# A change to a kernel

A Trainium2 kernel in Tile. Each change is traced through the code before it is run; then its result is given, and at the end why.

## The inputs

From the reference program:

~~~python
D_MODEL = 2048
BATCH = 1
SEQ = 512
DEPTH = 1
MEM_LEN = 256
EPS = 1e-6
NEG = -1e30
BIG = 1e30
NSA_HEADS = 8
NSA_KV_HEADS = 2
NSA_GROUP = NSA_HEADS // NSA_KV_HEADS
NSA_DK = 128
NSA_DV = 128
CMP_LEN = 32
CMP_STRIDE = 16
CMP_HIDDEN = 256
SEL_BLOCK = 64
SEL_TOP = 16
WINDOW = 512
NSA_QBLOCK = 64
GLA_HEADS = 4
GLA_DK = 128
GLA_DV = 256
GLA_GATE_RANK = 16
GLA_GATE_NORM = 16.0
GLA_CHUNK = 64
D_MIX = NSA_HEADS * NSA_DV + GLA_HEADS * GLA_DV
MEM_HEADS = 4
MEM_DH = 128
D_FF = -(-8 * D_MODEL // (3 * 256)) * 256
IN_SIZES = (
    NSA_HEADS * NSA_DK,
    NSA_KV_HEADS * NSA_DK, NSA_KV_HEADS * NSA_DV,
    NSA_KV_HEADS * NSA_DK, NSA_KV_HEADS * NSA_DV,
    NSA_KV_HEADS * NSA_DK, NSA_KV_HEADS * NSA_DV,
    3 * NSA_HEADS,
    GLA_HEADS * GLA_DK, GLA_HEADS * GLA_DK,
    GLA_HEADS * GLA_DV,
    GLA_GATE_RANK,
    GLA_HEADS * GLA_DV,
)
D_IN = sum(IN_SIZES)
kernel_name = 'hymba_nsa_gla_alibi_memory_block'
~~~

The reference program's inputs, by name, type and shape:

~~~text
x: float32 [1, 512, 2048]
mem: float32 [1, 256, 2048]
g_mix: float32 [1, 2048]
w_in: float32 [1, 2048, 5672]
b_nsa_gate: float32 [1, 24]
g_q: float32 [1, 128]
g_kc: float32 [1, 128]
g_ks: float32 [1, 128]
g_kw: float32 [1, 128]
pe_k: float32 [1, 32, 128]
pe_v: float32 [1, 32, 128]
w_ck1: float32 [1, 4096, 256]
w_ck2: float32 [1, 256, 128]
w_cv1: float32 [1, 4096, 256]
w_cv2: float32 [1, 256, 128]
g_nsa_out: float32 [1, 128]
w_gk2: float32 [1, 16, 512]
b_gk: float32 [1, 512]
g_gla_out: float32 [1, 256]
w_out: float32 [1, 2048, 2048]
g_cross: float32 [1, 2048]
g_mem: float32 [1, 2048]
w_cq: float32 [1, 2048, 512]
w_ck: float32 [1, 2048, 512]
w_cv: float32 [1, 2048, 512]
g_cq: float32 [1, 128]
g_ck: float32 [1, 128]
w_co: float32 [1, 512, 2048]
g_ffn: float32 [1, 2048]
w_gu: float32 [1, 2048, 11264]
w_down: float32 [1, 5632, 2048]
~~~

## The kernel

This version passes the check below. Parts that the changes do not touch are left out, as marked.

~~~python
import math
from contextlib import ExitStack
import numpy as np
import concourse.bass as bass
import concourse.tile as tile
from concourse import mybir
from concourse._compat import with_exitstack
F32 = mybir.dt.float32
F32R = mybir.dt.float32r
U32 = mybir.dt.uint32
AF = mybir.ActivationFunctionType
OP = mybir.AluOpType
AX = mybir.AxisListType
T = 512
D = 2048
KT = D // 128
MEM = 256
NT = T // 128
D_FF = 5632
NF = D_FF // 128
KP = KT // 2
NB = D_FF // 512
AHEAD = 150
EVICT = 170
NK = NF // 2
NH = 8
GH = 4
GATE_NORM = 16.0
EPS = 1e-6
HEAD_SCALE = 128.0 ** -0.5
LEVELS = (64, 32, 16, 8, 4, 2, 1)
UM = {s: 128 + 128 * n for n, s in enumerate(LEVELS)}
POFF = (0, 128, 384, 768)
PTB = 1
MIX_ORDER = (0, 1, 4, 5, 2, 3, 8, 9, 10, 11, 12, 6, 13, 14, 15, 7)
IN_ORDER = (1, 2, 8, 3, 9, 4, 10, 5, 11, 6, 12, 7, 13)
TOFF = (0, 512, 896, 1152)
W_SUM, W_NORM, W_LEVEL = 3, 2, 2
LAG = 3
SUMS = ((80, 190, 16), (222, 268, 4), (298, 311, 2), (323, 388, 10))
LATE_SUMS = 12
SV = {}
# ... lines 43 to 48 left out
NSV = _n
@with_exitstack
def hybrid_block(ctx: ExitStack, tc: tile.TileContext, x_t, mem_t, sv, cmat, umask, w_a, w_r67, w_v, w_vg, w_v3,
                 w_vsw, w_gk2, w_c1, w_c2, w_out, w_cq, w_ck, w_cv, w_co, w_gu, w_down, y_t):
    nc = tc.nc
    V, S, G, PE = nc.vector, nc.scalar, nc.gpsimd, nc.tensor
    const = ctx.enter_context(tc.tile_pool(name="const", bufs=1))
    held = ExitStack()
    pool_b = held.enter_context(tc.tile_pool(name="sbb", bufs=1))
    first = ExitStack()
    pool = first.enter_context(tc.tile_pool(name="sba", bufs=1, side="right"))
    LATE = {"X", "P", "PH", "PL", "Q", "n", "e", "st", "ss", "sm", "mn", "cf"}
    dram = ctx.enter_context(tc.tile_pool(name="dram", bufs=8, space=bass.MemoryType.DRAM))
    psp = ctx.enter_context(tc.tile_pool(name="ps", bufs=1, space=bass.MemoryType.PSUM))
    def sb(shape, tag, bufs, dt=F32):
        return (pool_b if tag in LATE else pool).tile(shape, dt, name=tag, tag=tag, bufs=bufs)
    def small(tag, bufs):
        return sb([128, 32], tag, bufs)
    def triple(tag):
        return small(tag, 2)[:, :3 * NT].rearrange("p (a i) -> p a i", i=NT)
    for tag, n, bufs in (("wh", 1024, 3), ("wl", 1024, 3), ("w", 1024, 2)):
        sb([128, n], tag, bufs, F32 if tag == "w" else F32R)
    def bank(tag):
        return psp.tile([128, 512], F32, name=tag, tag=tag, bufs={"mm": 3, "s": 2, "t": 2, "o": 1}[tag])
    BUFS = {"X": 32, "KV": 12, "M": 4, "Q": 4, "st": 4, "e": 2, "q1": 2, "n": 3, "on": 3, "rs": 1, "ss": 1}
    def row(tag, dt=F32):
        return sb([128, 512], tag, BUFS[tag], dt)
    last_mm = [None]
    def mm(*args, **kw):
        last_mm[0] = PE.matmul(*args, **kw)
    class Flows:
        def __init__(self):
            self.now, self.live, self.marks = 0, [], []
        def start(self, gen):
            f = [0, gen]
            self.live.append(f)
            self.step(f)
        def step(self, f):
            try:
                f[0] = self.now + next(f[1])
            except StopIteration:
                self.live.remove(f)
        def tick(self):
            self.now += 1
            while self.marks and self.marks[0][0] <= self.now:
                self.marks.pop(0)[1]()
            for f in list(self.live):
                if f[0] <= self.now:
                    self.step(f)
        def until(self, ready):
            while not ready():
                self.tick()
        def drain(self):
            self.until(lambda: not self.live)
    flows = Flows()
    td = [dram.tile([128, 2048], F32, name="td", tag="td", bufs=NK) for kp in range(NK)]
    def add_quarters(j, accumulate):
        dst = [td[i % NK][:, 1024 * (i // NK):1024 * (i // NK) + 1024] for i in (j, j - NK)]
        def go():
            if accumulate:
                i = G.dma_start(dst[0], dst[1] if j >= NK else w_down[1, j], accum_op=OP.add, max_dma_last_dim=2048)
            else:
                i = G.dma_start(dst[0], w_down[0 if j >= NK else 3, j % NK])
            tc.add_manual_dep(i.ins, last_mm[0].ins.name,
                              mybir.DependencyInfo(mybir.DependencyClass.Sync, mybir.DependencyReason.DATA),
                              reason="in its turn")
        return go
# ... lines 116 to 118 left out
    def split(hi, lo, src, gain=None):
        if gain is None:
            return S.copy(hi, src), V.tensor_sub(lo, src, hi)
        return (S.activation(hi, src, AF.Copy, scale=gain),
                V.scalar_tensor_tensor(lo, src, gain, hi, op0=OP.mult, op1=OP.subtract))
    last_cast = [None]
    def split_row(src, gain=None, tag="X"):
        pair = row(tag, F32R), row(tag, F32R)
        last_cast[0] = split(*pair, src, gain)[0]
        return pair
    class Weights:
        def __init__(self, src, cols, cut=1024, ahead=400, raws=(), step=1024):
            self.src, self.cols, self.cut, self.step, self.raws, self.parts = src, cols, cut, step, raws, []
            self.done = False
            if ahead:
                with tc.high_priority(offset=ahead):
                    while len(self.parts) * cut < cols:
                        self.load()
# ... lines 137 to 149 left out
        def __call__(self, a, n):
            if a // self.cut == len(self.parts):
                self.load()
            hi, lo = self.parts[a // self.cut]
            c = a % self.cut
            return hi[:, c:c + n], lo[:, c:c + n]
    def mm3(ps, lhs, rhs, start, stop, again=False):
        mm(ps, lhs[0], rhs[0], start=start, stop=False, skip_group_check=again)
        mm(ps, lhs[0], rhs[1], start=False, stop=False, skip_group_check=again)
        mm(ps, lhs[1], rhs[0], start=False, stop=stop, skip_group_check=again)
    def part(pair, a, n):
        return pair[0][:, a:a + n], pair[1][:, a:a + n]
    held_vecs = const.tile([128, 192], F32, name="vecs")
    vecs = held_vecs[:, :NSV]
    ident = const.tile([128, 128], F32, name="ident")
    cm = pool.tile([128, 640], F32, name="cm")
    nc.sync.dma_start(vecs, sv)
    S.preload_act_table_set("natural_log_exp_and_others")
    ones_r = pool.tile([128, 128], F32R, name="ones_r")
    dist, cdist = cm[:, 0:512], cm[:, 512:640]
    def vec(name, i=0, p=slice(0, 128)):
        a = SV[name][0] + i
        return vecs[p, a:a + 1]
    eps, one = vec("eps"), vec("one")
    ones = pool.tile([128, 64], F32, name="ones")
# ... lines 175 to 185 left out
    def inv_rms(dst, src, n, tmp):
        S.activation(dst, src, AF.Ln, bias=eps, scale=1.0 / n)
        S.activation(dst, dst, AF.Exp, scale=-0.5)
        S.activation(tmp, dst, AF.Square)
        V.scalar_tensor_tensor(tmp, src, n * EPS, tmp, op0=OP.add, op1=OP.mult)
        V.tensor_scalar(tmp, tmp, -0.5 / n, 1.5, op0=OP.mult, op1=OP.add)
        V.tensor_mul(dst, dst, tmp)
    def column_sums(sq, cols=T, tag="n", ps="s", wait=1, ahead=0):
        hi, lo = row(tag, F32R)[:, :cols], row(tag, F32R)[:, :cols]
        with tc.high_priority(offset=ahead):
            split(hi, lo, sq)
        yield wait
        ps = bank(ps)[:, :cols]
        mm(ps, ones_r, hi, start=True, stop=False)
        mm(ps, ones_r, lo, start=False, stop=True)
        return ps
    def token_norm(ss, n, cols=T):
        rs = row("rs")[:, :cols]
        ps = yield from column_sums(ss, cols, ahead=200)
        inv_rms(rs, ps, n, row("n")[:, :cols])
        return rs
    def token_norm_col(ss, n, tiles, more=None):
        ps = bank("s")
        for i in range(tiles):
            mm(ps[:, i:i + 1], ss[:, 128 * i:128 * i + 128], one, start=True, stop=more is None)
            if more is not None:
                mm(ps[:, i:i + 1], more[:, 128 * i:128 * i + 128], one, start=False, stop=True)
        rc = const.tile([128, 8], F32, name="rc", tag="rc", bufs=4)[:, :tiles]
        inv_rms(rc, ps[:, :tiles], n, const.tile([128, 32], F32, name="rt", tag="rt", bufs=1)[:, :tiles])
        return rc
# ... lines 216 to 221 left out
        sq = row("n")[:, :cols]
# ... lines 223 to 231 left out
    def wide(dt=F32):
        return sb([128, 544], "KS", 4, dt)
    def project(w, src, cols=T, m=128):
        ps = bank("mm")
        for kt in range(len(src)):
            mm3(ps[:m, :cols], w(m * kt, m), src[kt], start=kt == 0, stop=kt == len(src) - 1)
            if kt % (2 * T // cols) == 1:
                flows.tick()
        return ps[:m, :cols]
    def natural(src, lhs, cols, n, before=None, after=None, tags=("mm", "mm", "o", "mm"), fine=False):
        acc = [bank(tags[i]) for i in range(n)]
        for kq in range(4):
# ... lines 244 to 258 left out
    def natural_end(acc, a, b, r, dst):
        out = []
        for i, t in enumerate(acc):
            d = dst(i)
            out.append(d)
            if isinstance(d, tuple):
                split(*d, t[:, a:b], r[:, i:i + 1])
            else:
                S.activation(d, t[:, a:b], AF.Copy, scale=r[:, i:i + 1])
        return out
    def spill(t):
        d = dram.tile([128, 512], F32, name="spill")
        G.dma_start(d, t)
        return d
    xg = []
    ss = row("ss")
    first_x = []
    def load_x(kt):
        xr = row("st")
        with tc.high_priority(offset=0 if kt < 4 else 40 if kt < 8 else 100):
# ... lines 279 to 286 left out
        sq = row("n")
        with tc.high_priority(offset=200 if kt == KT - 1 else -20 if kt < 4 else 0):
            S.activation(sq, xr, AF.Square)
            V.tensor_add(ss, ss, sq)
    def x_ahead(kq):
        while kq and len(xg) < min(4 * kq + 4, KT):
            load_x(len(xg))
        if kq == 3:
            flows.start(x_norm())
    def x_lhs(kt, i):
        if kt == len(xg):
            load_x(kt)
        return part(xg[kt], 128 * i, 128)
    norm = {}
    def x_norm():
        norm["row"] = yield from token_norm(ss, D)
        norm["col"] = token_norm_col(ss, D, NT)
# ... lines 304 to 309 left out
    rc2 = small("rc2", 1)[:, :NT]
# ... lines 311 to 317 left out
    gates = pool.tile([128, NT, 24], F32, name="gates")
    def in_tile(n):
        return project(Weights(w_a[n], 2048), xg)
# ... lines 321 to 332 left out
        S.activation(gates, gates, AF.Exp, scale=-1.0)
        V.tensor_scalar(gates, gates, 1.0, None, op0=OP.add)
# ... lines 335 to 351 left out
    fold = pool.tile([128, 64], F32, name="fold")
# ... lines 353 to 355 left out
    def steps(t, *dims):
        return type(t)(t.tensor, t.offset, [t.ap[0], *dims])
    def block(j):
        a = 128 * (j // 2) if j % 2 else 256 + 128 * (j // 2)
        return slice(a, a + 128)
# ... lines 361 to 366 left out
        S.activation(t1, pz, AF.Abs, bias=b)
        S.activation(t1, t1, AF.Exp, scale=-1.0)
        S.activation(t1, t1, AF.Ln, bias=one)
        la = row("q1")
        V.tensor_scalar(la, pz, b, 0.0, op0=OP.add, op1=OP.min)
# ... lines 372 to 382 left out
        at = sb([128, 1280], "P", 2)
        G.memset(at[:, :512], 0.0)
        diag = at[:, :512].rearrange("p (j i) -> p j i", i=128)
        def place(s, ps):
            if s == 0:
                m = um[0][:, 0:128][:, None, :].to_broadcast([128, NT, 128])
                V.copy_predicated(diag, m, ps.rearrange("p (j i) -> p j i", i=128))
                return
            c = UM[s]
            k = 64 // s
            m = um[c // 512][:, c % 512:c % 512 + 128].rearrange("p (u n s) -> p u n s", u=2, s=s)
            V.copy_predicated(steps(at, (256 + s, 2), (128, 2), (2 * s, k), (1, s)),
                              m[:, :, None].to_broadcast([128, 2, 2, k, s]),
                              steps(ps, (s, 2), (128, 2), (2 * s, k), (1, s)))
# ... lines 397 to 402 left out
        def level(s, ex):
            def v(t):
                return t.rearrange("p (n t s) -> p n t s", t=2, s=s)
            V.tensor_mul(v(ex)[:, :, 0], v(k)[:, :, 0], v(ex)[:, :, 0])
            if s == 256:
                for a, b in ((256, 384), (384, 256)):
                    V.tensor_mul(ex[:, a:a + 128], q[:, b:b + 128], ex[:, a:a + 128])
            else:
                V.tensor_mul(v(ex)[:, :, 1], v(q)[:, :, 0 if s == 128 else 1], v(ex)[:, :, 1])
            return ex
# ... lines 413 to 461 left out
        before = None
# ... lines 463 to 489 left out
        sq, s1 = row("on"), row("on")
# ... lines 491 to 527 left out
    def compress_unit(acc, which, lu, halves):
        w = Weights(w_c1[which, lu], 2048)
        for l in range(8):
            c = 128 * (l % 4)
            hi, lo = w(256 * l, 256)
            both = (acc[:, :256], halves[l // 4][:, c:c + 128], hi)
            high = (acc[:64, :256], halves[l // 4][:, c:c + 64], lo)
            first, last = lu == 0 and l == 0, lu == 3 and l == 7
            for i, m in enumerate((both, high) if first else (high, both)):
                mm(*m, start=first and i == 0, stop=last and i == 1)
            if l % 4 == 3:
                flows.tick()
# ... lines 540 to 546 left out
        S.activation(h1, pre, AF.Exp, scale=-1.0)
        V.tensor_scalar(h1, h1, 1.0, None, op0=OP.add)
# ... lines 549 to 558 left out
    def short_rows(n):
        us = []
        for kv in range(2):
            ps = in_tile(n + kv)
            u = row("KV")
            V.tensor_mul(u, ps, rs)
            us.append(u)
        return us
# ... lines 567 to 569 left out
    vc = pool.tile([96, 256], F32R, name="vc")
    done = set()
    def finish(gen, name):
        yield from gen
        done.add(name)
# ... lines 575 to 612 left out
    def nsa_head(h, ps):
# ... lines 614 to 617 left out
        sq = row("n")
# ... lines 619 to 629 left out
        V.tensor_scalar(sl, sl, slope, None, op0=OP.mult)
# ... lines 631 to 637 left out
        def coefficients(b):
            V.reciprocal(cf[:, b, :], sm[:, b, :])
            V.tensor_mul(cf[:, b, :], cf[:, b, :], gates[:, :, 3 * h + b])
        pc, pc3 = sb([128, NT, 32], "pc", 1), sb([128, NT, 3, 32], "pc3", 1)
        def visible(i, s):
            V.scalar_tensor_tensor(pc[:, i], cdist[:, 32 * i:32 * i + 32], sl[:, i:i + 1], s, op0=OP.mult, op1=OP.add)
        def weigh_blocks():
            V.tensor_reduce(mn[:, 0, :], pc, axis=AX.X, op=OP.min)
            V.tensor_sub(pc, mn[:, 0, :][:, :, None].to_broadcast([128, NT, 32]), pc)
            V.tensor_mul(pc, pc, sc[:, :, None].to_broadcast([128, NT, 32]))
            S.activation(pc, pc, AF.Exp)
            V.reduce_sum(sm[:, 0, :], pc, axis=AX.X)
            coefficients(0)
            V.tensor_mul(pc3, pc[:, :, None, :].to_broadcast([128, NT, 3, 32]),
                         cf[:, 0, :][:, :, None, None].to_broadcast([128, NT, 3, 32]))
        ps_ = []
        def scale(b):
            coefficients(1 + b)
            for i in range(NT):
                n = 128 * (i + 1)
                pi = ps_[b][:, POFF[i]:POFF[i] + n]
                V.tensor_scalar(pi, pi, cf[:, 1 + b, i:i + 1], None, op0=OP.mult)
# ... lines 660 to 694 left out
        for b in range(2):
            pt = sb([128, 1280], "PH", PTB, F32R), sb([128, 1280], "PL", PTB, F32R)
            def turn(j):
                n = 128 * (NT - j)
                tp = bank("t")
                for i in range(j, NT):
                    PE.transpose(tp[:, 128 * (i - j):128 * (i - j) + 128],
                                 ps_[b][:, POFF[i] + 128 * j:POFF[i] + 128 * j + 128], ident)
                split(*part(pt, TOFF[j], n), tp[:, :n])
            def weigh(j):
                n = 128 * (NT - j)
                mm3(o[:, 128 * j:], part(vsw[j], 256 * b + 128 * kv, 128), part(pt, TOFF[j], n),
                    start=False, stop=b == 1 and j == NT - 1)
# ... lines 708 to 720 left out
        sq = row("on")
# ... lines 722 to 735 left out
    def swish_gate(m, ps):
        t = row("st")
        G.dma_start(t, mix[8 + m])
        r1, e = row("q1"), row("st")
        V.tensor_mul(r1, ps, rs)
        S.activation(e, r1, AF.Exp, scale=-1.0)
        S.activation(e, e, AF.Ln, bias=one)
        S.activation(e, e, AF.Exp, scale=-1.0)
        V.tensor_mul(r1, r1, e)
        V.tensor_mul(t, t, r1)
        mix[8 + m] = spill(t) if m < 6 else t
# ... lines 747 to 772 left out
    ss = row("ss")
    x1g, x1d = [], []
    mem = {"k": [], "v": []}
    def load_mem(kt, hi, lo, raw, squares):
        t = row(raw)
        (nc.sync if squares else G).dma_start(t, mem_t[:, MEM * kt:MEM * kt + 512])
# ... lines 779 to 785 left out
        sq = row("n" if kt else "rs")
        S.activation(sq, t, AF.Square)
        if kt:
            V.tensor_add(mem["ss"], mem["ss"], sq)
# ... lines 790 to 808 left out
    def mem_norm():
        s = mem["ss"][:, :MEM]
        V.tensor_add(s, s, mem["ss"][:, MEM:])
        yield 1
        mem["col"] = token_norm_col(s, D, 2)
# ... lines 814 to 817 left out
        ss, f, tmp = [small(t, 2)[:, :8] for t in ("sm", "mn", "cf")]
# ... lines 819 to 843 left out
    def project_keys():
        flows.start(mem_norm())
        acc_k = [bank("t"), bank("t")]
        for kq in range(4):
            w = Weights(w_ck[kq], 2048)
            for k in range(4):
                kt = 4 * kq + k
                for i in range(2):
                    mm3(acc_k[i], part(mem["k"][kt], 128 * i, 128), w(512 * k, 512), start=kt == 0, stop=kt == KT - 1)
                flows.tick()
        flows.start(mem_keys(acc_k))
# ... lines 855 to 862 left out
    for m in range(KT):
        ps = begun[m] if m < 2 else project(Weights(w_out[m], 2048), mixp)
        added = V.tensor_add(xs[m], ps, xs[m])
        if m % 2 == 0:
            x1d.append(dram.tile([128, 1024], F32, name="x1", tag="x1", bufs=KP))
# ... lines 868 to 875 left out
        if 2 <= m < 10:
            with tc.issue_after(squared.ins), tc.issue_after(added.ins), tc.issue_after(x_in.ins):
                place_mem(m - 2)
        if m == 10:
            project_keys()
    rc = []
    def cross_norm(ss):
        yield 1
        r = token_norm_col(ss, D, NT)
        r2 = const.tile([128, 8], F32, name="rc", tag="rc", bufs=4)[:, :4]
        V.tensor_mul(r2, r, r)
        rc.extend((r, r2))
    flows.start(cross_norm(ss))
    oc = []
    def cross_head(h, ps, wait):
# ... lines 891 to 894 left out
        sq = row("n")
        S.activation(sq, ps, AF.Square)
        yield 3
        pn = bank("s")
        for i in range(NT):
            mm(pn[:, i:i + 1], sq[:, 128 * i:128 * i + 128], one, start=True, stop=True)
        cf = triple("cf")
        sc, tmp, v = cf[:, 0], cf[:, 1], cf[:, 2]
# ... lines 903 to 907 left out
        for a in range(2):
            yield 1
            s = bank("s")
            for i in range(2):
                mm3(s[:, MEM * i:MEM * i + MEM], part(q, 128 * (2 * a + i), 128), part(ckp, MEM * h, MEM),
                    start=True, stop=True)
            p = row("e")
            two = slice(2 * a, 2 * a + 2)
            V.tensor_reduce(mn[:, 0, two], s.rearrange("p (i n) -> p i n", i=2), axis=AX.X, op=OP.max, negate=True)
            V.tensor_mul(mn[:, 0, two], mn[:, 0, two], sc[:, two])
            for i in range(2):
                j = 2 * a + i
                S.activation(p[:, MEM * i:MEM * i + MEM], s[:, MEM * i:MEM * i + MEM], AF.Exp,
                             bias=mn[:, 0, j:j + 1], scale=sc[:, j:j + 1], accum_out=sm[:, 0, j:j + 1])
            V.reciprocal(mn[:, 1, two], sm[:, 0, two])
            for i in range(2):
                j = 2 * a + i
                pi = p[:, MEM * i:MEM * i + MEM]
                V.tensor_scalar(pi, pi, mn[:, 1, j:j + 1], None, op0=OP.mult)
            halves.append(p)
        yield 3
# ... lines 929 to 942 left out
    sb([128, 24], "pad", 1)
    first.close()
    pool1 = ctx.enter_context(tc.tile_pool(name="sb1", bufs=1, side="right", reuse_waits="tile"))
    BUFS2 = {"T2": 8, "raw": 3, "qh": 5, "ql": 4, "PA": 16, "PB": 16, "C": 8, "hT": 1}
    COLS2 = {"raw": 2048, "qh": 1024, "ql": 1024, "PB": 1280}
    def sb1(tag, dt=F32):
        return pool1.tile([128, COLS2.get(tag, 512)], dt, name=tag, tag=tag, bufs=BUFS2[tag])
    for tag in ("T2", "raw", "qh", "ql"):
        sb1(tag)
    pool1.tile([128, 24], F32, name="pad")
    done_split = [None]
    def split_cols(raw, a, n):
        hi, lo = sb1("qh", F32R), sb1("ql", F32R)
        done_split[0] = split(hi[:, :n], lo[:, :n], raw[:, a:a + n])
        return hi, lo
    def wide_weights(src, ahead, queue):
        with tc.high_priority(offset=ahead):
            raw = sb1("raw")
            w = []
            for a in (0, 1024):
                queue.dma_start(raw[:, a:a + 1024], src[:, a:a + 1024])
                w.append(split_cols(raw, a, 1024))
        return lambda a, n: part(w[a // 1024], a % 1024, n)
    def behind(splits, h, wait=0):
        with tc.issue_after(splits[0].ins), tc.issue_after(splits[1].ins):
            flows.start(cross_head(h, qs[h], wait))
    def mem_again(n):
        with tc.high_priority(offset=150):
            load_mem(2 * n, row("X", F32R), row("X", F32R), "st", False)
    ws = [wide_weights(w_cq[h], 400, G) for h in (2, 3)]
    behind(done_split[0], 0)
    behind(done_split[0], 1, 4)
    qs.append(project(ws[0], x1g))
    wv = []
    def value_weights(j):
        with tc.high_priority(offset=150):
            if j % 2 == 0:
                wv.append(sb1("raw"))
            raw, a = wv[j // 2], 1024 * (j % 2)
            nc.sync.dma_start(raw[:, a:a + 1024], w_cv[j // 2, :, a:a + 1024])
            return split_cols(raw, a, 1024)
    halves = [value_weights(0)]
    behind(done_split[0], 2, 3)
    qs.append(project(ws[1], x1g))
    mem_again(0)
    with tc.issue_after(mem["split"][0].ins), tc.issue_after(mem["split"][1].ins):
        halves.append(value_weights(1))
    behind(mem["split"], 3)
    acc_v = [bank("mm"), bank("mm")]
    for j in range(8):
# ... lines 993 to 996 left out
        order = [(k, i) for k in range(2) for i in range(2)]
        for k, i in order if j < 7 else sorted(order, key=lambda o: o[1]):
            kt = 2 * j + k
            mm3(acc_v[i], part(mem["v"][kt], 128 * i, 128), part(halves[j], 512 * k, 512),
                start=kt == 0, stop=kt == KT - 1)
        flows.tick()
        flows.tick()
    cv = natural_end(acc_v, 0, 512, mem["col"], lambda i: row("st"))
    def co_part(ps, w, m, hs):
        for h in hs:
            mm3(ps, part(w, 256 * h + 128 * (m % 2), 128), oc[h], start=h == 0, stop=h == 3)
    both_raw = {}
    def raw_pair(p):
        both_raw[p] = raw = sb1("raw")
        if p < KP:
            nc.sync.dma_start(raw[:, :1024], w_co[p])
        if 0 <= p - LAG < KP:
            nc.sync.dma_start(raw[:, 1024:1536], w_gu[0, p - LAG, :, 1536:2048])
            nc.sync.dma_start(raw[:, 1536:2048], w_gu[0, p - LAG, :, 0:512])
    def co_weights(p, ahead=60):
        with tc.high_priority(offset=ahead):
            raw_pair(p)
            return split_cols(both_raw[p], 0, 1024)
# ... lines 1020 to 1033 left out
    pool2 = ctx.enter_context(tc.tile_pool(name="sb2", bufs=1, reuse_waits="tile"))
    def sb2(tag, dt=F32):
        return pool2.tile([128, COLS2.get(tag, 512)], dt, name=tag, tag=tag, bufs=BUFS2[tag])
    for tag in ("C", "hT", "PA", "PB"):
        sb2(tag)
    x1 = []
    for g in x1d:
        if len(x1) < 8:
            for c in (0, 512):
                t = sb2("PA")
                G.dma_start(t, g[:, c:c + 512])
                x1.append(t)
        else:
            t = sb2("PB")
            G.dma_start(t[:, :1024], g)
            x1 += [t[:, c:c + 512] for c in (0, 512)]
    for m in range(4):
        co_part(ps4[m], ws[m // 2], m, (3,))
    ss, ssd = sb2("hT"), dram.tile([128, 512], F32, name="ss", tag="ss", bufs=1)
    combos, x2d = [], []
    def begin_combos(m, x):
        if m % 2 == 0:
            if m < KT - 2:
                t = sb2("PB")
                both = t[:, 0:512], t[:, 512:1024], t
            else:
                both = sb2("C"), sb2("C")
            combos.append(both)
        both = combos[-1]
        S.activation(both[m % 2], x, AF.Copy, scale=vec("g_ffn", m))
        if m % 2:
            first = sb2("PA", F32R), sb2("PA", F32R)
            combos[-1] = [first, None, both]
            if m < KT - 1:
                q = both[2][:, :1024].rearrange("p (a c) -> p a c", a=2)[:, :, :256]
                split(*[t.rearrange("p (a c) -> p a c", a=2) for t in first], q)
            else:
                for i in range(2):
                    split(*part(first, 256 * i, 256), both[i][:, :256])
    def form_sums(kp):
        both = combos[kp][2]
        a, b = [[t[:, 256 * i:256 * i + 256] for i in range(2)] for t in both[:2]]
        s1 = both[2][:, 1024:] if kp < KP - 1 else sb2("C")[:, :256]
        V.tensor_add(s1, a[1], b[1])
        V.tensor_sub(a[1], a[0], a[1])
        V.tensor_sub(a[0], s1, a[0])
        V.tensor_sub(b[0], b[0], a[0])
        rest = sb2("PB", F32R), sb2("PB", F32R)
        combos[kp][1] = rest
        if kp < KP - 1:
            split(*rest, both[2])
        else:
            split(*part(rest, 0, 512), both[0])
            split(*part(rest, 512, 512), both[1])
            split(*part(rest, 1024, 256), s1)
    def factor(kp, a, i):
        return part(combos[kp][a > 1], 256 * (0, 1, 3, 4, 0, 1, 2)[a] + 128 * i, 128)
    def add_tile(m):
        xr = x1[m]
        if m < 4:
            ps = ps4[m]
        else:
            ps = bank("mm")
            co_part(ps, ws[m // 2], m, range(4))
        V.tensor_add(xr, ps, xr)
        if m % 4 == 0:
            x2d.append(dram.tile([128, 2048], F32, name="x2", tag="x2", bufs=4))
        S.dma_start(x2d[-1][:, 512 * (m % 4):512 * (m % 4) + 512], xr)
        begin_combos(m, xr)
        sq = ss if m == 0 else sb2("C")
        S.activation(sq, xr, AF.Square)
        if m == 1:
            G.dma_start(ssd, sq)
        elif m:
            G.dma_start(ssd if m % 2 else ss, sq, accum_op=OP.add)
    kept = [None] * KP
    def weights_1(n, kp):
        raw = sb1("raw")
        nc.sync.dma_start(raw[:, :1536], w_gu[n, kp, :, 512:2048])
        V.tensor_sub(raw[:, 0:1024], raw[:, 0:1024], raw[:, 512:1536])
        a = split_cols(raw, 0, 1024)
        V.tensor_add(raw[:, 1536:2048], raw[:, 0:512], raw[:, 1024:1536])
        kept[kp] = sb1("T2")
        S.copy(kept[kp], raw[:, 1536:2048])
        b = split_cols(raw, 1024, 1024)
        return part(b, 512, 512), part(b, 0, 512), part(a, 0, 512), part(a, 512, 512)
    def weights_2(n, kp):
        raw = sb1("raw")
        nc.sync.dma_start(raw[:, :1024], w_gu[n, kp, :, 0:1024])
        V.tensor_sub(raw[:, 1024:1536], raw[:, 0:512], kept[kp])
        a = split_cols(raw, 0, 1024)
        b = split_cols(raw, 1024, 512)
        return part(a, 0, 512), part(b, 0, 512), part(a, 512, 512)
    def weights_a(kp):
        p = kp + LAG
        with tc.high_priority(offset=60):
            if p >= KP:
                if p not in both_raw:
                    both_raw[p] = raw = sb1("raw")
                    for i in range(2):
                        if kp + i < KP:
                            nc.sync.dma_start(raw[:, 1024 * i:1024 * i + 512], w_gu[0, kp + i, :, 1536:2048])
                            nc.sync.dma_start(raw[:, 1024 * i + 512:1024 * i + 1024], w_gu[0, kp + i, :, 0:512])
                            both_raw[p + i] = raw
                a = split_cols(both_raw[p], 1024 * ((p - KP) % 2), 1024)
            else:
                a = split_cols(both_raw[p], 1024, 1024)
        return part(a, 0, 512), part(a, 512, 512)
    splits_b = {}
    def weights_b(n, kp):
        raw = sb1("raw")
        nc.sync.dma_start(raw[:, :1536], w_gu[n, kp, :, 512:2048])
        V.tensor_sub(raw[:, 0:1024], raw[:, 0:1024], raw[:, 512:1536])
        a = split_cols(raw, 0, 1024)
        V.tensor_add(raw[:, 1536:2048], raw[:, 0:512], raw[:, 1024:1536])
        kept[kp] = sb1("T2")
        S.copy(kept[kp], raw[:, 1536:2048])
        b = split_cols(raw, 1536, 512)
        splits_b[kp] = done_split[0]
        return part(b, 0, 512), part(a, 0, 512), part(a, 512, 512)
    def weights_c(n, kp):
        raw = sb1("raw")
        nc.sync.dma_start(raw[:, :1024], w_gu[n, kp, :, 0:1024])
        V.tensor_sub(raw[:, 0:512], raw[:, 0:512], kept[kp])
        a = split_cols(raw, 0, 1024)
        return part(a, 0, 512), part(a, 512, 512)
    def product(banks, kp, a, w, start, stop, again):
        for i in range(2):
            mm3(banks[i], factor(kp, a, i), w, start=start, stop=stop, again=again)
    PHASE_1 = (4, 0, 5, 3)
    PHASE_2 = (1, 2, 6)
    def phase(load, banks, plan, middle, last, fresh, ahead, extra, fence=()):
        ws = {}
        def weights(kp):
            with tc.high_priority(offset=AHEAD if kp > 1 else ahead), ExitStack() as behind:
                if kp == 2:
                    for i in fence:
                        behind.enter_context(tc.issue_after(i.ins))
                ws[kp] = load(kp)
        for kp in range(2):
            weights(kp)
        for p, a in enumerate(plan):
            for kp in range(2):
                product(banks[p], kp, a, ws[kp][p], fresh and kp == 0, False, not fresh)
        for kp in range(2, KP):
            weights(kp)
            for p in last if kp == KP - 1 else middle:
                product(banks[p], kp, plan[p], ws[kp][p], False, kp == KP - 1, not fresh)
            for go in extra.get(kp, ()):
                go()
    GRP = [range(g, min(g + 2, NB)) for g in range(0, NB, 2)]
    hd = [dram.tile([128, 7 * 512 * len(g)], F32, name="h", tag=f"h{g[0]}", bufs=1) for g in GRP]
    def turn(hs, n, k, tag="s"):
        def go():
            ps = [bank(tag), bank(tag)]
            for f in range(2):
                c = 256 * k + 128 * f
                for i in range(NT):
                    PE.transpose(ps[f][:, 128 * i:128 * i + 128], hs[i][:, c:c + 128], ident)
            e, o, a, b = [sb1("T2") for _ in range(4)]
            S.copy(e, ps[0])
            S.copy(o, ps[1])
            x, y = slice(0, 256), slice(256, 512)
            V.tensor_sub(a[:, x], e[:, y], o[:, y])
            V.tensor_sub(b[:, x], e[:, x], e[:, y])
            V.tensor_sub(a[:, y], a[:, x], e[:, x])
            V.tensor_add(b[:, y], o[:, x], a[:, y])
            d = hd[n // 2].rearrange("q (p c) -> q p c", p=7)
            c = 512 * (n % 2) + 256 * k
            S.dma_start(d[:, 0, c:c + 256], e[:, x])
            for p, t in ((1, o), (3, a), (5, b)):
                S.dma_start(d[:, p:p + 2, c:c + 256], t.rearrange("q (p c) -> q p c", p=2))
        return go
    first_banks = [bank("t"), bank("t")], [bank("s"), bank("s")]
    def first_products(kp, w):
        for i, banks in enumerate(first_banks):
            product(banks, kp, i, w[i], kp == 0, kp == KP - 1, False)
    for p in range(KP):
        if 1 <= p < KP - 1:
            ws.append(co_weights(p + 1))
        if p >= LAG:
            w = weights_a(p - LAG)
        for m in (2 * p, 2 * p + 1):
            add_tile(m)
        if p >= LAG:
            first_products(p - LAG, w)
        if 0 < p < KP - 1:
            form_sums(p - 1)
    for kp in range(KP - LAG, KP):
        first_products(kp, weights_a(kp))
    tw = {(step, kp): dram.tile([128, 1024], F32, name="tw", tag="tw", bufs=8) for kp in range(4) for step in (1, 3)}
    def make_sum(step, kp, accumulate):
        def go():
            src = ((w_down[0, kp], w_down[1, kp]) if step == 1 else (w_down[2, kp], td[kp][:, 1024:]))[accumulate]
            if accumulate:
                i = G.dma_start(tw[step, kp], src, accum_op=OP.add, max_dma_last_dim=2048)
            else:
                i = G.dma_start(tw[step, kp], src)
            tc.add_manual_dep(i.ins, last_mm[0].ins.name,
                              mybir.DependencyInfo(mybir.DependencyClass.Sync, mybir.DependencyReason.DATA),
                              reason="in its turn")
        return go
    assert len(sums) == 2 * LATE_SUMS
    ready_made = sums + [make_sum(*k, accumulate) for k in tw for accumulate in range(2)]
    def two_sums():
        return {kp: [ready_made.pop(0)] for kp in (3, 7) if ready_made}
    rc2 = []
    gate = []
    hs = None
    fence = ()
    for n in range(NB):
        if n == 0:
            b1, bp = first_banks
            u, c11 = [sb2("C") for _ in range(2)], [sb2("C") for _ in range(2)]
            with tc.high_priority(offset=2 * EVICT):
                for i in range(2):
                    fa = S.copy(u[i], b1[i])
                for i in range(2):
                    fv = V.tensor_add(c11[i], u[i], bp[i])
            bu, b2, b3 = [bank("mm"), bank("mm")], [bank("mm"), bank("o")], [bank("t"), bank("t")]
            def last_sums():
                with tc.high_priority(offset=AHEAD):
                    for kp in (KP - 2, KP - 1):
                        with tc.issue_after(splits_b[kp - KP + 3][0].ins), tc.issue_after(splits_b[kp - KP + 3][1].ins):
                            form_sums(kp)
            phase(lambda kp: weights_b(n, kp), (bu, b2, b3), (4, 5, 3), (1, 2, 0), (0, 1, 2), True, 40,
                  {2: [last_sums]}, (fa, fv))
        else:
            b1 = c11 = [bank("mm"), bank("mm")]
            bu = [bank("s"), bank("s")]
            b2 = [bank("t"), bank("t")]
            b3 = [bank("mm"), bank("o")]
            phase(lambda kp: weights_1(n, kp), (bu, b1, b2, b3), PHASE_1, (2, 3, 1, 0), (1, 0, 2, 3), True, AHEAD, two_sums(),
                  fence)
            u = [sb2("C") for _ in range(2)]
        c22 = [sb2("C") for _ in range(2)]
        with tc.high_priority(offset=EVICT):
            for i in range(2):
                if n:
                    fa = S.copy(u[i], b1[i])
                V.tensor_add(u[i], u[i], bu[i])
            for i in range(2):
                V.tensor_add(c22[i], u[i], b2[i])
            for i in range(2):
                fv = V.tensor_add(c22[i], c22[i], b3[i])
        extra = {}
        if hs:
            extra = {2: [turn(hs, n - 1, 0)], 4: [turn(hs, n - 1, 1)], 6: [lambda: gate.append(last_mm[0])]}
            extra.update(two_sums())
        if n == 0:
            def scales():
                ss2 = sb2("C")
                G.dma_start(ss2, ssd)
                rc2.append(token_norm_col(ss, D, NT, ss2))
            phase(lambda kp: weights_c(n, kp), (b2, b3), (2, 6), (0, 1), (0, 1), False, AHEAD, {3: [scales]}, (fv,))
            rc2 = rc2[0]
        else:
            phase(lambda kp: weights_2(n, kp), (b1, b2, b3), PHASE_2, (1, 0, 2), (0, 1, 2), False, AHEAD, extra,
                  (fa, fv))
        g1, g2 = [sb2("C") for _ in range(2)], [sb2("C") for _ in range(2)]
        with tc.high_priority(offset=EVICT):
            for i in range(2):
                fa = S.activation(g1[i], c11[i], AF.Silu, scale=rc2[:, i:i + 1])
            for i in range(2):
                V.tensor_add(g2[i], u[i], b2[i])
            for i in range(2):
                fv = V.tensor_add(u[i], u[i], b3[i])
        fence = fa, fv
        for i in range(2):
            S.activation(g2[i], g2[i], AF.Silu, scale=rc2[:, 2 + i:3 + i])
        for i in range(2):
            V.scalar_tensor_tensor(g1[i], u[i], rc2[:, i:i + 1], g1[i], op0=OP.mult, op1=OP.mult)
        for i in range(2):
            V.scalar_tensor_tensor(g2[i], c22[i], rc2[:, 2 + i:3 + i], g2[i], op0=OP.mult, op1=OP.mult)
        hs = g1 + g2
    STEPS = ((6,), (0, 3), (4, 5), (1, 2))
    quad = [(i, j) for i in range(2) for j in range(2)]
    groups, dw = {}, {}
    SPLIT_AT = {(1, 3): (1, 6)}
    for s in (1, 2, 3):
        SPLIT_AT[s, 4], SPLIT_AT[s, 5] = (s, 10), (s, 14)
        if s > 1:
            SPLIT_AT[s, 0], SPLIT_AT[s, 1], SPLIT_AT[s, 2], SPLIT_AT[s, 3] = (s - 1, 18), (s, 2), (s, 4), (s, 6)
    h_raw = {}
    def split_h(step, g):
        n = 512 * len(GRP[g])
        for a in STEPS[step]:
            hi, lo = sb2("PB", F32R), sb2("PB", F32R)
            split(hi[:, :n], lo[:, :n], h_raw.pop((a, g))[:, :n])
            groups[a, g] = hi, lo
    def load_h(step, g):
        n = 512 * len(GRP[g])
        for a in STEPS[step]:
            raw = h_raw[a, g] = sb2("PB")
            i = G.dma_start(raw[:, :n], hd[g][:, a * n:a * n + n])
            if step == 0 and g in (2, 3):
                tc.add_manual_dep(i.ins, gate[-1].ins.name,
                                  mybir.DependencyInfo(mybir.DependencyClass.Sync, mybir.DependencyReason.DATA),
                                  reason="in its turn")
        if (step, g) not in SPLIT_AT:
            split_h(step, g)
    def late_splits(step, kp):
        for (s, g), at in SPLIT_AT.items():
            if at == (step, kp):
                with tc.issue_after(done_split[0][0].ins), tc.issue_after(done_split[0][1].ins):
                    split_h(s, g)
    def load_w(step, kp):
        with tc.high_priority(offset=AHEAD):
            raw = sb1("raw")
            x, y = raw[:, :1024], raw[:, 1024:]
            if step == 0:
                nc.sync.dma_start(x, w_down[3, kp])
                nc.sync.dma_start(y, w_down[3, kp + 1])
            elif step == 1:
                nc.sync.dma_start(x, w_down[0, kp])
                nc.sync.dma_start(y, tw.get((1, kp), w_down[1, kp]))
            elif step == 2:
                nc.sync.dma_start(raw, td[kp])
                x, y = y, x
# ... lines 1353 to 1365 left out
    def down_product(step, r, kp, which):
        a, c = STEPS[step][r], 256 * (kp % 4)
        fresh = (step, r) != (2, 0)
        for x in which:
            i, j = quad[x]
            mm3(banks[r][x], part(groups[a, kp // 4], c + 128 * i, 128), part(dw[step, kp][r], 512 * j, 512),
                start=fresh and kp == 0, stop=kp == NK - 1, again=not fresh)
    res = {}
    def turn_x2(m, raw):
        b, j = m // 8, m % 8 // 4
        if m % 8 == 0:
            res[1, b] = [sb1("T2") for _ in range(4)]
            if b:
                res[0, b] = [sb2("C") for _ in range(4)]
            else:
                res[0, b] = [sb2("PA") for _ in range(4)]
        ps = bank("t")
        for i in range(NT):
# ... lines 1384 to 1387 left out
    def store(x, a, b):
        i, j = quad[x]
        c = 1024 * b + 512 * j
        nc.sync.dma_start(y_t[2 * a + i, :, c:c + 512], res[a, b][x])
    def gather(op, a, b, src, x, last=False, halves=False):
        if halves:
            i, j = quad[x]
            for c, queue in ((0, nc.sync), (256, nc.scalar)):
                op(res[a, b][x][:, c:c + 256], res[a, b][x][:, c:c + 256], src[x][:, c:c + 256])
                n = 1024 * b + 512 * j + c
                queue.dma_start(y_t[2 * a + i, :, n:n + 256], res[a, b][x][:, c:c + 256])
            return
        op(res[a, b][x], res[a, b][x], src[x])
        if last:
            store(x, a, b)
    def gather_all(*steps):
        for s in steps:
            for x in range(4):
                gather(*s[:4], x, *s[4:])
    ADD, SUB = V.tensor_add, V.tensor_sub
    SETS = ("mm", "o", "t", "t"), ("s", "s", "mm", "mm")
# ... lines 1409 to 1411 left out
    for step, plan in enumerate(STEPS):
        rs_ = range(len(plan))
        if step == 0:
            banks[0] = banks[1]
        elif step == 1:
            banks = [[bank(t) for t in SETS[r]] for r in rs_]
        elif step == 2:
            banks[1] = [bank(t) for t in SETS[1]]
        else:
            banks = [[bank(t) for t in SETS[r]] for r in rs_]
        for kp in range(NK):
# ... lines 1423 to 1425 left out
            if kp in (1, NK - 1):
                for r in rs_ if kp == 1 or step == 2 else reversed(rs_):
                    for x in range(4):
                        for k in (kp - 1, kp):
                            down_product(step, r, k, (x,))
                        if step == 3 and kp == NK - 1:
                            gather(ADD, *((0, 0), (1, 0))[r], banks[r], x, True, (r, x) == (0, 3))
            elif 1 < kp < NK - 2:
                for r in rs_:
                    down_product(step, r, kp, range(4))
            if step == 0 and kp % 2 and 5 <= kp < 21:
                for m in (kp - 5, kp - 4):
                    if m % 4 == 0:
                        raw = sb1("raw")
                        nc.sync.dma_start(raw, x2d[m // 4])
                    turn_x2(m, raw)
            if step == 0 and kp in (2, 4):
                turn(hs, NB - 1, kp // 2 - 1, "t")()
            if step == 0 and kp in (5, 11):
                load_h(0, len(GRP) - (2 if kp == 5 else 1))
            if step < 3 and kp % 4 == 3:
                load_h(step + 1, kp // 4)
        if step < 3:
            load_h(step + 1, len(GRP) - 1)
        with tc.high_priority(offset=EVICT):
            if step == 0:
                gather_all((ADD, 0, 1, banks[0]))
            elif step == 1:
                gather_all((ADD, 0, 1, banks[1]), (ADD, 1, 1, banks[1]), (ADD, 0, 0, banks[0]))
            elif step == 2:
                u = [sb2("C") for x in range(4)]
                for x in range(4):
                    S.copy(u[x], banks[0][x])
# ... lines 1459 to 1461 left out
        if step == 2:
            for x in range(4):
                store(x, 0, 1)
            gather_all((SUB, 1, 1, u, True), (ADD, 1, 0, u))
_OUT = (4, 128, 2048)
def _a_tiles(w):
    k, n = w.shape
    return np.ascontiguousarray(w.reshape(k // 128, 128, n // 128, 128).transpose(2, 1, 0, 3)).reshape(
        n // 128, 128, k)
def _b_group(w):
    return np.ascontiguousarray(w.reshape(4, 4, 128, w.shape[1]).transpose(0, 2, 1, 3)).reshape(4, 128, -1)
# ... lines 1473 to 1501 left out
    tiles = []
# ... lines 1503 to 1512 left out
    def col(v):
        return v.reshape(-1, 128).T
    sv = np.zeros((128, NSV), f)
    def put(name, v):
        s = SV[name]
        sv[:, s[0]:s[1]] = v
# ... lines 1519 to 1528 left out
    def c1(w):
        return np.ascontiguousarray(w.reshape(4, 8, 128, 256).transpose(0, 2, 1, 3)).reshape(4, 128, 2048)
    def c2(w):
        return w.reshape(2, 128, 128).transpose(1, 0, 2)
# ... lines 1533 to 1552 left out
def kernel(**inputs):
    import concourse.bacc as bacc
    from concourse.bass_utils import run_bass_kernel_spmd
    arrays = _pack(inputs)
    nc = bacc.Bacc("TRN2", target_bir_lowering=False, num_devices=1)
    args = [nc.dram_tensor(k, v.shape, mybir.dt.from_np(v.dtype), kind="ExternalInput").ap()
            for k, v in arrays.items()]
    args.append(nc.dram_tensor("out_0_dram", _OUT, F32, kind="ExternalOutput").ap())
    with tile.TileContext(nc) as tc:
        hybrid_block(tc, *args)
    r = run_bass_kernel_spmd(nc, [arrays], core_ids=[0])
    return r.results[0]["out_0_dram"].reshape(1, T, D)
~~~

## The check

Each version is built for the chip and then run in the instruction-level simulator with its race detector on. The run must end, and the outputs must be finite and agree with the reference within bounds. A version can fail by a data race, a semaphore race, a deadlock, NaN or inf, wrong values, a read of memory that it has not written, or a refusal by the build. The simulator fills memory that was never written with NaN and refuses most reads of bytes that still belong to an earlier tile. Tile gives a tile its slot at its first write; tiles of one tag take their slots in the order in which the code first writes them, while other ready work may be reordered; a deadlock over slots is found when the kernel is built.

## Change 1, to the kernel above

~~~diff
--- before.py
+++ after.py
@@ -1100,12 +1100,26 @@
             x2d.append(dram.tile([128, 2048], F32, name="x2", tag="x2", bufs=4))
         S.dma_start(x2d[-1][:, 512 * (m % 4):512 * (m % 4) + 512], xr)
         begin_combos(m, xr)
-        sq = ss if m == 0 else sb2("C")
-        S.activation(sq, xr, AF.Square)
-        if m == 1:
-            G.dma_start(ssd, sq)
-        elif m:
-            G.dma_start(ssd if m % 2 else ss, sq, accum_op=OP.add)
+    squares = {}
+    def load_square(m, gate):
+        t = squares[m] = sb2("C") if m else ss
+        i = G.dma_start(t, x2d[m // 4][:, 512 * (m % 4):512 * (m % 4) + 512])
+        tc.add_manual_dep(i.ins, gate.ins.name,
+                          mybir.DependencyInfo(mybir.DependencyClass.Sync, mybir.DependencyReason.DATA),
+                          reason="in its turn")
+    def add_squares(now, then):
+        def go():
+            with tc.issue_after(done_split[0][0].ins):
+                for m in now:
+                    S.activation(squares[m], squares[m], AF.Square)
+            for m in now:
+                if m == 1:
+                    G.dma_start(ssd, squares[m])
+                elif m:
+                    G.dma_start(ssd if m % 2 else ss, squares[m], accum_op=OP.add)
+            for m in then:
+                load_square(m, last_mm[0])
+        return go
     kept = [None] * KP
     def weights_1(n, kp):
         raw = sb1("raw")
@@ -1221,6 +1235,13 @@
             form_sums(p - 1)
     for kp in range(KP - LAG, KP):
         first_products(kp, weights_a(kp))
+        if kp == KP - 3:
+            for m in range(5):
+                load_square(m, last_mm[0])
+        elif kp == KP - 2:
+            add_squares((0, 1, 2), (5, 6))()
+        else:
+            add_squares((3, 4), (7, 8))()
     tw = {(step, kp): dram.tile([128, 1024], F32, name="tw", tag="tw", bufs=8) for kp in range(4) for step in (1, 3)}
     def make_sum(step, kp, accumulate):
         def go():
@@ -1257,13 +1278,19 @@
                         with tc.issue_after(splits_b[kp - KP + 3][0].ins), tc.issue_after(splits_b[kp - KP + 3][1].ins):
                             form_sums(kp)
             phase(lambda kp: weights_b(n, kp), (bu, b2, b3), (4, 5, 3), (1, 2, 0), (0, 1, 2), True, 40,
-                  {2: [last_sums]}, (fa, fv))
+                  {2: [last_sums, add_squares((5, 6), (9, 10))], 3: [add_squares((7, 8), (11, 12))],
+                   4: [add_squares((9, 10), (13, 14))], 5: [add_squares((11, 12), (15,))], 6: [add_squares((13, 14), ())],
+                   7: [add_squares((15,), ())]}, (fa, fv))
+            G.dma_start(ss, ssd, accum_op=OP.add)
         else:
             b1 = c11 = [bank("mm"), bank("mm")]
             bu = [bank("s"), bank("s")]
             b2 = [bank("t"), bank("t")]
             b3 = [bank("mm"), bank("o")]
-            phase(lambda kp: weights_1(n, kp), (bu, b1, b2, b3), PHASE_1, (2, 3, 1, 0), (1, 0, 2, 3), True, AHEAD, two_sums(),
+            extra = two_sums()
+            if n == 1:
+                extra[2] = [scales]
+            phase(lambda kp: weights_1(n, kp), (bu, b1, b2, b3), PHASE_1, (2, 3, 1, 0), (1, 0, 2, 3), True, AHEAD, extra,
                   fence)
             u = [sb2("C") for _ in range(2)]
         c22 = [sb2("C") for _ in range(2)]
@@ -1281,30 +1308,40 @@
             extra = {2: [turn(hs, n - 1, 0)], 4: [turn(hs, n - 1, 1)], 6: [lambda: gate.append(last_mm[0])]}
             extra.update(two_sums())
         if n == 0:
-            def scales():
-                ss2 = sb2("C")
-                G.dma_start(ss2, ssd)
-                rc2.append(token_norm_col(ss, D, NT, ss2))
-            phase(lambda kp: weights_c(n, kp), (b2, b3), (2, 6), (0, 1), (0, 1), False, AHEAD, {3: [scales]}, (fv,))
-            rc2 = rc2[0]
+            phase(lambda kp: weights_c(n, kp), (b2, b3), (2, 6), (0, 1), (0, 1), False, AHEAD,
+                  {}, (fv,))
         else:
             phase(lambda kp: weights_2(n, kp), (b1, b2, b3), PHASE_2, (1, 0, 2), (0, 1, 2), False, AHEAD, extra,
                   (fa, fv))
-        g1, g2 = [sb2("C") for _ in range(2)], [sb2("C") for _ in range(2)]
+        g1 = [sb2("C") for _ in range(2)] if n else c11
+        g2 = [sb2("C") for _ in range(2)]
         with tc.high_priority(offset=EVICT):
-            for i in range(2):
-                fa = S.activation(g1[i], c11[i], AF.Silu, scale=rc2[:, i:i + 1])
+            if n:
+                for i in range(2):
+                    fa = S.activation(g1[i], c11[i], AF.Silu, scale=rc2[0][:, i:i + 1])
             for i in range(2):
                 V.tensor_add(g2[i], u[i], b2[i])
             for i in range(2):
                 fv = V.tensor_add(u[i], u[i], b3[i])
-        fence = fa, fv
-        for i in range(2):
-            S.activation(g2[i], g2[i], AF.Silu, scale=rc2[:, 2 + i:3 + i])
-        for i in range(2):
-            V.scalar_tensor_tensor(g1[i], u[i], rc2[:, i:i + 1], g1[i], op0=OP.mult, op1=OP.mult)
-        for i in range(2):
-            V.scalar_tensor_tensor(g2[i], c22[i], rc2[:, 2 + i:3 + i], g2[i], op0=OP.mult, op1=OP.mult)
+        fence = (fa, fv) if n else (fv,)
+        def gates(u=u, c22=c22, g1=g1, g2=g2, first=n == 0):
+            r = rc2[0]
+            if first:
+                for i in range(2):
+                    S.activation(g1[i], g1[i], AF.Silu, scale=r[:, i:i + 1])
+            for i in range(2):
+                S.activation(g2[i], g2[i], AF.Silu, scale=r[:, 2 + i:3 + i])
+            for i in range(2):
+                V.scalar_tensor_tensor(g1[i], u[i], r[:, i:i + 1], g1[i], op0=OP.mult, op1=OP.mult)
+            for i in range(2):
+                V.scalar_tensor_tensor(g2[i], c22[i], r[:, 2 + i:3 + i], g2[i], op0=OP.mult, op1=OP.mult)
+        if n:
+            gates()
+        else:
+            def scales(gates=gates):
+                with tc.issue_after(last_mm[0].ins):
+                    rc2.append(token_norm_col(ss, D, NT))
+                gates()
         hs = g1 + g2
     STEPS = ((6,), (0, 3), (4, 5), (1, 2))
     quad = [(i, j) for i in range(2) for j in range(2)]
~~~

### Trace

1. The hunks, in order.
- Hunk 1: `add_tile` loses the squares. New `load_square` reloads x2 tile m from DRAM `x2d` into a "C" tile (m>0) or `ss` (m=0); `add_squares` squares in place and DMA-accumulates into `ss` or `ssd`.
- Hunk 2: the tail loop (kp 5, 6, 7) issues loads 0..8 and squares 0..4.
- Hunk 3: block n=0's first phase issues squares 5..15, then `G.dma_start(ss, ssd, accum_op=OP.add)`; block n=1's first phase calls `scales` at kp=2.
- Hunk 4: the old `scales` and its `ss2` tile go; `g1 = c11` for n=0; the gating moves into `gates`, deferred for n=0; `rc2` stays a list; `scales` takes a PSUM "s" bank through `token_norm_col`.

2. Is every square loaded before it is squared? Loads: 0..4 at kp=5, (5,6) at kp=6, (7,8) at kp=7, then 9..15 in pairs. Squares: (0,1,2), (3,4), (5,6), (7,8), (9,10), (11,12), (13,14), (15). Each m appears once in both lists, load first. The source `x2d[m // 4][:, 512 * (m % 4):...]` is the slice that `add_tile` wrote with `S.dma_start`. `x2d` has `bufs=4` and four tiles. All loads have a writer.

3. Are the sums complete? `ss` gets tile 0 by load and in-place `Square`, then even m by accumulate. `ssd` gets m=1 by plain copy, odd m by accumulate. The final `G.dma_start(ss, ssd, accum_op=OP.add)` adds the two. The Trainium skill, "DMA: Bandwidth & Descriptors", says accumulating DMAs must be issued from GpSimd and must wait for earlier DMAs on the same bytes. All are issued from `G`, and each touches the tile `ss` or `ssd`, so Tile chains them. `token_norm_col(ss, D, NT)` with `more=None` gives one matmul per column with `start=True, stop=True`. The values agree with the old two-term sum.

4. Names. `scales` is defined at the end of trip n=0 and used at n=1, after definition. `gates` binds `u, c22, g1, g2` as defaults, so the later rebinding does not reach it. `rc2[0]` at n=1 is read after `scales` has appended at kp=2 of the first phase. `turn(hs, 0, 0)` runs in n=1's second phase, after `gates` of block 0 in code order. `hs = g1 + g2` is `c11 + g2` for n=0, which holds the gated result. The old `fa` for n=1's second fence is set by `fa = S.copy(u[i], b1[i])`. No name is undefined.

5. Do the "C" tiles fit, with `BUFS2["C"] = 8`, while squares are loaded? Entering the tail, pair 7's `both = sb2("C"), sb2("C")` is held until `form_sums(7)` at kp=2 of block 0: 2 slots. Loads 1..4 make 6, loads 5 and 6 make 8; squares 1 and 2 free two once their DMAs read them. Loads 7 and 8 take those; 3 and 4 are freed. Held: both(2), squares 5..8 (4), two free. Then `u` (2) makes 8, and `c11` needs 2 more.

6. Can `c11` get slots? Pair 7 and squares 5 and 6 are freed by `form_sums(7)` and by `add_squares((5, 6), ...)`, both at kp=2. In `phase`, `weights(2)` is issued under `tc.issue_after(i.ins)` for `fence = (fa, fv)`, where `fv = V.tensor_add(c11[i], u[i], bp[i])`. Squaring 5 and 6 is issued after `done_split[0][0]`, which at kp=2 is the ScalarE half of the split of `raw[:, 1536:2048]` in `weights_b(0, 2)`. That copy reads bytes written by `V.tensor_add(raw[:, 1536:2048], ...)`, a VectorE instruction placed behind `fv`. So squares 5 and 6 follow the `c11` write, and 7 and 8 follow later splits.

7. Can `both` of pair 7 free first? `form_sums(7)` is issued after `splits_b[7 - 8 + 3]`, that is `splits_b[2]`, also behind `fv`. It further needs `s1 = sb2("C")[:, :256]`, a tile first written after `c11` in code order. So `both` cannot free before `c11` is written. At the point of `fv` the tag needs both(2) + squares 5..8 (4) + `u` (2) + `c11` (2) = 10 slots of 8. Even without the fence: squares 5..8 could free only through the `issue_after` edges to `done_split`, and those hang on `fv`. The first `c11` write already has no slot: eight are held by tiles whose release follows it. This is a cycle: `c11` write, then `weights_b(0, 2)` add, then split, then `Square` of 5, then its DMA, then the slot for `c11`.

8. Check of the count in step 5: are loads 7 and 8 really written before `u`? They are issued in `add_squares((3, 4), (7, 8))()` in the tail loop, before the block loop, and tiles of one tag are first written in code order. Squares 5 and 6 are loaded at kp=6 and appear in a `now` list only at `2: [last_sums, add_squares((5, 6), (9, 10))]`. The count stands. In the passing version the same point held both(2) + `u` (2) + `c11` (2) = 6, since each `sq` was freed right after its DMA.

9. A later place: block n=1. Block 0's `u`, `c11`, `c22`, `g2` fill all 8 "C" slots until `gates` runs inside `scales`. `scales` needs `bank("s")`, tag `bufs` 2, both held by n=1's `bu = [bank("s"), bank("s")]`, first written at kp=0. `bu` is released only by `V.tensor_add(u[i], u[i], bu[i])`, whose `u` for n=1 needs two "C" slots. Those free only after `gates` of block 0, which reads `rc2[0]`, which needs the "s" bank. This is a second independent cycle over slots.

10. Operands: `S.activation` in place on SBUF tiles and `Silu` on `c11`, an SBUF tile for n=0, are legal for ScalarE. No DMA touches PSUM. No pool grows; `ss2` is removed. No refusal for space or operands follows from the printed lines.

11. Weighing. Reads, values and orderings close in steps 2 to 4 and 10. Two slot cycles remain, both certain on every schedule. The first met is the "C" shortage at the `c11` write of block 0 (steps 6 to 8); the second is the "s" bank and "C" cycle in block 1 (step 9), which would stop the kernel even if the first were avoided. The forecast is a deadlock over slots, found when the kernel is built.

Verdict before the run: it deadlocks (chance of passing: 2 in 100).

### Result

The version deadlocked.

~~~text
DeadlockException: Deadlock detected!
Tile raw_9594 (needed by I-9595, InstDMACopy from kernel.py::1159) is waiting for a slot of tag 'raw' (without tag= or offset=, a tile's tag is its name) of pool 'sb1' (bufs=3); all of that tag's slots are held by raw_9453, raw_9514, raw_9554.
Tile C_9377 (needed by I-9381, InstTensorTensor from kernel.py::1273) is waiting for a slot of tag 'C' (without tag= or offset=, a tile's tag is its name) of pool 'sb2' (bufs=8); all of that tag's slots are held by C_9248, C_9249, C_9336, C_9338, C_9363, C_9365, C_9375, C_9376.
If the tiles on a line above must be live at the same time, raise bufs= for their tag or give some of them another tag.
  line 1598, in kernel: with tile.TileContext(nc) as tc:
~~~

## Trying a fix

Steps 5 to 8 found it: C_9377 is the first `c11`; holders C_9248 and C_9249 are pair 7, C_9336 to C_9365 squares 5 to 8, C_9375 and C_9376 `u`. Two fewer loads fit eight slots; step 9's "s" bank cycle needs curing too.

~~~diff
--- before.py
+++ after.py
@@ -1242,5 +1242,5 @@
             add_squares((0, 1, 2), (5, 6))()
         else:
-            add_squares((3, 4), (7, 8))()
+            add_squares((3, 4), ())()
     tw = {(step, kp): dram.tile([128, 1024], F32, name="tw", tag="tw", bufs=8) for kp in range(4) for step in (1, 3)}
     def make_sum(step, kp, accumulate):
@@ -1279,6 +1279,6 @@
                             form_sums(kp)
             phase(lambda kp: weights_b(n, kp), (bu, b2, b3), (4, 5, 3), (1, 2, 0), (0, 1, 2), True, 40,
-                  {2: [last_sums, add_squares((5, 6), (9, 10))], 3: [add_squares((7, 8), (11, 12))],
-                   4: [add_squares((9, 10), (13, 14))], 5: [add_squares((11, 12), (15,))], 6: [add_squares((13, 14), ())],
+                  {2: [last_sums, add_squares((5, 6), (7, 8))], 3: [add_squares((7, 8), (9, 10))],
+                   4: [add_squares((9, 10), (11, 12))], 5: [add_squares((11, 12), (13, 14))], 6: [add_squares((13, 14), (15,))],
                    7: [add_squares((15,), ())]}, (fa, fv))
             G.dma_start(ss, ssd, accum_op=OP.add)
@@ -1290,5 +1290,5 @@
             extra = two_sums()
             if n == 1:
-                extra[2] = [scales]
+                extra[2] = [gates]
             phase(lambda kp: weights_1(n, kp), (bu, b1, b2, b3), PHASE_1, (2, 3, 1, 0), (1, 0, 2, 3), True, AHEAD, extra,
                   fence)
@@ -1309,6 +1309,9 @@
             extra.update(two_sums())
         if n == 0:
+            def scales():
+                with tc.issue_after(last_mm[0].ins):
+                    rc2.append(token_norm_col(ss, D, NT))
             phase(lambda kp: weights_c(n, kp), (b2, b3), (2, 6), (0, 1), (0, 1), False, AHEAD,
-                  {}, (fv,))
+                  {5: [scales]}, (fv,))
         else:
             phase(lambda kp: weights_2(n, kp), (b1, b2, b3), PHASE_2, (1, 0, 2), (0, 1, 2), False, AHEAD, extra,
@@ -1338,9 +1341,4 @@
         if n:
             gates()
-        else:
-            def scales(gates=gates):
-                with tc.issue_after(last_mm[0].ins):
-                    rc2.append(token_norm_col(ss, D, NT))
-                gates()
         hs = g1 + g2
     STEPS = ((6,), (0, 3), (4, 5), (1, 2))
~~~

At `c11` the tag "C" now holds pair 7, squares 5 and 6, `u` and `c11`: eight. `form_sums(7)` then takes a slot that square 5 frees, which needs nothing later. `scales` runs in block 0's second phase, where both "s" banks are free, and the gating stays in block 1, freeing four slots before its `u`. The remaining risk is the scheduling of `s1` at a full tag, or a fault that the build stop concealed. Chance of passing: 77 in 100.

The patched version passed the check.

The pass confirms that the patched version has a slot order that ends, with values in bounds; it was not run on a chip. The patch cures the fault. It gives up the reload of squares 7 and 8 in the tail and the norm's deferral into block 1, while squares and gating stay deferred. The lighter loading and the move of `scales` were not tested apart, so the second is not proven necessary by a run.

## Why change 1 failed

The deciding rule comes from the kernel's `bufs` counts and from Tile's slot rule: a first write gets a slot only when fewer than `bufs` tiles of its tag are live, and a release ordered behind that write cannot supply it. Before the change each `sq` was released after its square and its DMA, neither of which waited for the `c11` write, so `both`, `u` and `c11` were six lasting holders of eight.

On a chip. The build stops while the instructions are being ordered, so no program exists and nothing reaches a chip.

The trace in hindsight. One sentence of step 7 is false: it says that even without the fence the splits behind `done_split` hang on `fv`. The fence on `weights(2)` is what puts them behind `fv`, as step 6 states; the products of kp=0 and kp=1 that free the split tiles use the "mm", "o" and "t" banks, not the "s" banks that `fv` reads. Steps 5 to 8 decided the case. The wait for a "raw" slot was not foreseen, and is likely a consequence of the stalled weight work. Step 9's second cycle, over the "s" banks and "C" in block n=1, is not named in the message and was never run on its own. It holds on the printed lines, and the patched version takes `scales` out of that block. The failing build did not test the sums and reloads of steps 2 and 3. The patched version ran the same reload and accumulate code with values in bounds, though with loads 7 to 15 issued at later places.

To carry over. When a change loads tiles early into a shared tag and consumes them later, count the live tiles of that tag at each later first write against `bufs`. Follow each holder's release through `issue_after` fences to see whether it lies behind the write that waits. Do the same for every other tag that the moved code uses, PSUM banks included.
